# A change to a kernel

A Trainium2 kernel in raw Bass. Each change is traced through the code before it is run; then its result is given, and at the end why.

## The inputs

From the reference program:

~~~python
D_MODEL = 1024
BATCH = 1
SEQ = 512
DEPTH = 2
CHUNK = 64
MEM_LEN = 256
N_MIXERS = 2
N_A = (DEPTH + 1) // 2
N_B = DEPTH // 2
D_LRU = D_MODEL // 2
LRU_BLOCKS = 8
LRU_BLK = D_LRU // LRU_BLOCKS
CONV_WIDTH = 4
LRU_C = 8.0
FOX_HEADS = 8
FOX_HD = 64
FOX_WIDTH = FOX_HEADS * FOX_HD
Q_BLOCK = 128
XA_HEADS = 4
XA_HD = 128
XA_WIDTH = XA_HEADS * XA_HD
D_FF = 4 * D_MODEL
EPS = 1e-6
NEG_INF = -1e30
D_RWKV = D_MODEL // 2
HEAD_SIZE = 64
N_HEADS = D_RWKV // HEAD_SIZE
D_DECAY_LORA = max(32, int(round(1.8 * D_MODEL ** 0.5 / 32)) * 32)
D_AAA_LORA = max(32, int(round(1.8 * D_MODEL ** 0.5 / 32)) * 32)
D_MV_LORA = max(32, int(round(0.7 * D_MODEL ** 0.5 / 32)) * 32)
D_GATE_LORA = max(32, int(round(0.6 * D_MODEL ** 0.8 / 32)) * 32)
D_POOL = D_MODEL // 2
POOL_WINDOWS = (2, 4, 8, 16)
N_POOL_GROUPS = len(POOL_WINDOWS)
POOL_GROUP = D_POOL // N_POOL_GROUPS
D_FF_2 = ((8 * D_MODEL // 3 + 255) // 256) * 256
N_IN = N_SHIFT + D_POOL + 2 * D_MODEL
def setup_inputs(seed=0):
    out = dict(first_inputs(seed))
    for name, value in second_inputs(seed + 1).items():
        if name != "x":
            out[name + "_2"] = value
    return out
def setup_inputs(seed=0):
    import zlib
    import numpy as np
    out = dict(_drawn_inputs(seed))
    spreads = {}
    factors = {'norm_mem': 8.0,
     'xa_q_gain': 8.0,
     'xa_k_gain': 8.0,
     'b_rgate': 8.0,
     'b_igate': 8.0,
     'fox_q_gain': 8.0,
     'fox_k_gain': 8.0,
     'norm1_g_2': 3.423,
     'v_down_2': 5.148,
     'mu_v_2': 8.0,
     'w_up_2': 8.0,
     'a0_2': 8.0,
     'a_up_2': 3.713,
     'v0_2': 41.435,
     'v_up_2': 5.525,
     'k_k_2': 35.336,
     'k_a_2': 5.481,
     'r_k_2': 2.855,
     'lnx_g_2': 7.761,
     'lnx_b_2': 64.0,
     'pool_scale_2': 5.754,
     'norm2_g_2': 7.276}
    for name, (base, spread) in spreads.items():
        noise = np.random.default_rng([zlib.crc32(name.encode()), seed]).standard_normal(out[name].shape)
        drawn = base * np.exp(spread * noise) if base else spread * noise
        out[name] = __import__('jax').numpy.asarray(drawn.astype(out[name].dtype))
    for name, factor in factors.items():
        out[name] = (out[name] * factor).astype(out[name].dtype)
    return out
~~~

## The kernel

This version passes the check below. Parts that the changes do not touch are left out, as marked.

~~~python
from contextlib import ExitStack
import concourse.bass as bass
from concourse import mybir
F32 = mybir.dt.float32
F32R = mybir.dt.float32r
ALU = mybir.AluOpType
ACT = mybir.ActivationFunctionType
AX = mybir.AxisListType
P = 128
D = 1024
T = 512
KT = D // P
# ... lines 13 to 21 left out
SLAB = 256
BANKS = 8
# ... lines 24 to 42 left out
def vector_rows():
    tiles = [
# ... lines 45 to 60 left out
class Plan:
    def __init__(self):
        self.job = {}
        self.slab = {}
# ... lines 65 to 67 left out
    def add(self, *key):
        assert key not in self.job, key
        self.job[key] = self.n
        self.n += 1
# ... lines 72 to 74 left out
    def slab_jobs(self, name, layer, s, blocks):
        self.slab[name, layer, s] = len(self.last)
        for b in range(blocks):
            self.add(name, layer, s, b)
        self.last.append(self.n - 1)
    def lin(self, name, layer, slabs, blocks=2):
        for s in range(slabs):
            self.slab_jobs(name, layer, s, blocks)
# ... lines 83 to 88 left out
    def mixed(self, name, layer, slabs, blocks, other, other_layer, first):
        for s in range(slabs):
            self.slab_jobs(name, layer, s, blocks)
# ... lines 92 to 94 left out
    def attend(self, name, layer, units):
        for i in range(units + VALUES):
            if i < units:
                self.add(name + "_s", layer, i)
            if TURN <= i < units + TURN:
                self.add(name + "_t", layer, i - TURN)
            if i >= VALUES:
                self.add(name + "_o", layer, i - VALUES)
    def walk(self):
        for t in range(KT):
# ... lines 105 to 140 left out
        for l in range(2):
# ... lines 142 to 232 left out
                    self.lin(name, (l, p), 1)
            self.lin("wo2", l, 4)
            self.add("ms", 5 + 2 * l)
            self.add("rb", 5 + 2 * l)
            for c, n in enumerate(CHUNKS2):
# ... lines 238 to 245 stand in the diff
            self.add("outT", i)
class Seq:
    def __init__(self, eng, sem):
        self.eng, self.sem, self.n = eng, sem, 0
    def mark(self, ins):
        self.n += 1
        ins.then_inc(self.sem, 1)
    def step(self, ins):
        self.mark(ins)
        self.settle()
    def settle(self):
        self.eng.wait_ge(self.sem, self.n)
def program(nc, d, out):
    plan = Plan()
    J = plan.job
    VEC = vector_rows()
    ctx = ExitStack()
    with ctx:
        def sb(name, shape, dt=F32, at=None):
            return (at or ctx).enter_context(nc.sbuf_tensor(name, shape, dt))
        def sem(name):
            return ctx.enter_context(nc.semaphore(name))
        psum = ctx.enter_context(nc.psum_tensor("psum", [P, BANKS, 512], F32))
        xT = sb("xT", [P, KT, T])
        raw = sb("raw", [P, 2, KT, SLAB])
        whi = sb("whi", [P, 2, KT, SLAB], F32R)
        wlo = sb("wlo", [P, 2, KT, SLAB], F32R)
# ... lines 273 to 292 left out
        gmod = sb("gmod", [P, 4, 8])
        omm = sb("omm", [P, 31])
        nsp = sb("nsp", [P, 4])
        tiny = sb("tiny", [P, 8, 8])
        gq8 = sb("gq8", [P, 2])
        stat = sb("stat", [P, 3, 2 * RING])
# ... lines 299 to 305 stand in the diff
        hl = sb("hl", [P, KT, T], F32R, e)
        e.close()
        ho = sb("ho", [P, 2 * KT * T])
        e = ExitStack()
        mh = sb("mh", [P, KT, T], F32R, e)
        ml = sb("ml", [P, KT, T], F32R, e)
        e.close()
        mo = sb("mo", [P, 2 * KT * T])
# ... lines 314 to 326 left out
        B = 4 * T
# ... lines 328 to 332 left out
        memT = carve(rest, 0, KT, MEM)
# ... lines 334 to 337 left out
        n_rstd = carve(rest, B + 5 * T, T)
        n_val = carve(rest, B + 6 * T, 3, T)
        f_t = carve(rest, B, 2, T)
        f_v = carve(rest, B + 2 * T, 2, T)
        ada = carve(rest, B + 9 * T, 2, KT, ADA_COLS)
        ada_acc = carve(rest, B + 9 * T + 2 * KT * ADA_COLS, N_MOD)
# ... lines 344 to 397 left out
        o_val = carve(ho, 0, KT, T)
        o_tok = carve(mo, 0, NT, D)
        made = {}
        def S(name):
            if name not in made:
                made[name] = ctx.enter_context(nc.semaphore(name))
            return made[name]
# ... lines 405 to 414 left out
        hi_done = S("hi_done")
        raw_used = S("raw_used")
        written = S("written")
        bank_read = [S(f"bank_read{i}") for i in range(BANKS)]
# ... lines 419 to 425 left out
        def bank(job):
            return psum[:, job % BANKS, :]
        def ready(eng, job, more=0):
            eng.wait_ge(written, job + 1 + more)
        def evacuated(eng, job, more=0):
            eng.wait_ge(bank_read[job % BANKS], job // BANKS + 1 + more)
        def vals(ni):
            return KT * sum(n not in RAW_NORMS for n in range(ni))
# ... lines 434 to 466 left out
        def _(sp):
# ... lines 468 to 474 left out
            def slab(g, src, K=KT, n=SLAB, more=0):
                if g >= 2:
                    sp.wait_ge(raw_used, g - 1 + more)
                sp.dma_start(raw[:, g % 2, 0:K, 0:n], src).then_inc(landed[g % 2], 16)
            def lin(name, layer, w, col, slabs=2):
                for s in range(slabs):
                    slab(plan.slab[name, layer, s], cols(w)[:, :, col + s * SLAB:col + (s + 1) * SLAB])
# ... lines 482 to 506 left out
            for l in range(2):
# ... lines 508 to 516 left out
                for p in range(4):
# ... lines 518 to 522 left out
                    for name in ("pa", "pb"):
                        slab(plan.slab[name, (l, p), 0],
                             cols(d[{"pa": "proj_a_2", "pb": "proj_b_2"}[name]][l])[:, :, p * SLAB:(p + 1) * SLAB], K=4)
                lin("wo2", l, d["w_out_2"][l], 0, 4)
                wg, wd = d["w_gu_2"][l], d["w_down_2"][l]
                for c in range(2):
                    g0 = plan.slab["fg", (l, c, 0), 0]
# ... lines 530 to 533 left out
                    for i in range(4):
                        slab(g0 + 8 + i, cols(wd)[:, c * KT:(c + 1) * KT, i * SLAB:(i + 1) * SLAB])
                for i in range(3):
                    g0 = plan.slab["fg", (l, 2, i), 0]
                    slab(g0, cols(wg)[:, :, 2 * D + i * SLAB:2 * D + (i + 1) * SLAB])
                    slab(g0 + 1, cols(wg)[:, :, 2 * D + D_FF2 + i * SLAB:2 * D + D_FF2 + (i + 1) * SLAB])
                for i in range(4):
                    slab(plan.slab["fd", (l, 2), i], cols(wd)[:, 16:22, i * SLAB:(i + 1) * SLAB], K=6)
# ... lines 542 to 547 left out
        def _(pool):
# ... lines 549 to 596 left out
            pool.sem_inc(hid_done, 2)
            pool.sem_inc(ada_done, 16)
            per = N_MOD // ADA_COLS // CHUNKS1
            for l in range(2):
# ... lines 601 to 613 left out
                n0 = l * CHUNKS1 * per
                for c in loop(pool, CHUNKS1):
                    for s in range(per):
                        pool.wait_ge(ada_done, 8 * (n0 + s) + 8 + c * (8 * per))
# ... lines 618 to 655 left out
        def _(act):
            q = Seq(act, S("act_seq"))
            def hi(g, c=0, slabs=0, last=None, jobs=0):
                if g >= len(plan.last):
                    return
                act.wait_ge(landed[g % 2], 16 * (g // 2 + 1) + 8 * slabs * c)
                if g >= 2:
                    act.wait_ge(written, (plan.last[g - 2] if last is None else last) + 1 + jobs * c)
                act.activation(whi[:, g % 2, :, :], raw[:, g % 2, :, :], ACT.Copy).then_inc(hi_done, 1)
            def free(ins, job):
                ins.then_inc(bank_read[job % BANKS], 1)
            def evac(name, layer, dest, slabs=range(2), n=T, func=ACT.Copy, high=True):
                for s in slabs:
                    if high:
                        hi(plan.slab[name, layer, s] + 1)
                    for b in range(2):
                        j = J[name, layer, s, b]
                        ready(act, j)
                        free(act.activation(dest(2 * s + b), bank(j)[:, 0:n], func), j)
            def evac_tokens(name, layer, dest, tiles, slabs=range(2), high=True):
                for s in slabs:
                    if high:
                        hi(plan.slab[name, layer, s] + 1)
                    for b in range(tiles):
                        j = J[name, layer, s, b]
                        ready(act, j)
                        free(act.activation(dest[:, b, s * SLAB:(s + 1) * SLAB], bank(j)[:, 0:SLAB], ACT.Copy), j)
            def norm_squares(ni, tiles=range(KT)):
                for t in tiles:
                    x_ready(act, ni, t)
                    if t >= 3:
                        act.wait_ge(S("norm_added"), 7 * ni + max(1, t - 3))
                    act.activation(n_sq[:, t % 3, :], xT[:, t, :], ACT.Square).then_inc(S("norm_sq"), 1)
            def norm_root(ni):
# ... lines 690 to 697 stand in the diff
            def raw_hi(ni, gain, tiles):
                for t in tiles:
                    x_ready(act, ni, t)
                    act.activation(hh[:, t, :], xT[:, t, :], ACT.Copy, scale=gain(t)).then_inc(S("norm_hi"), 1)
            def squares(sq, tiles):
                for i, x in enumerate(tiles):
                    act.activation(sq[:, i, :], x, ACT.Square).then_inc(S("head_sq"), 1)
            def roots(rs, l, first, n=T):
                for i in range(4):
                    j = J["hn", l, first + i]
                    ready(act, j)
                    free(act.activation(rs[:, i, :], bank(j)[:, 0:n], ACT.Sqrt, bias=epst[:, 0:1]), j)
            def attention(name, l, units, base, parts, cols, o):
                for i in range(units + STORE):
                    if i < units:
# ... lines 713 to 715 left out
                        for s, (dst, src, scale) in enumerate(parts(i)):
                            c = 2 * (i % RING) + s
                            ins = act.activation(dst, src, ACT.Exp, bias=stat[:, 0, c:c + 1], scale=scale,
# ... lines 719 to 739 left out
            for t in range(MT_):
                q.mark(act.activation(mem_sq, mem_tok[:, t, :], ACT.Square, accum_out=tiny[:, 0, t:t + 1]))
                q.settle()
            act.activation(tiny[:, 1, 0:2], tiny[:, 0, 0:2], ACT.Sqrt, scale=1.0 / D, bias=epst[:, 0:1])\
               .then_inc(S("mem_root"), 1)
            hi(0)
# ... lines 746 to 749 left out
            for l in range(2):
                def mem_high(m):
                    for t in range(KT):
                        act.activation(mh[:, t, m * MEM:(m + 1) * MEM], memT[:, t, :], ACT.Copy,
                                       scale=V("norm_mem", 8 * m + t)).then_inc(S("mem_hi"), 1)
                if l == 0:
# ... lines 756 to 760 left out
                    hi(1)
# ... lines 762 to 770 left out
                    hi(plan.slab["u", 0, 0])
                    roots(m_rs, 0, 0, MEM)
                    norm_hi(0)
# ... lines 774 to 779 left out
                    act.activation(cact[:, :], vec[:, VEC["c_2"][0]:VEC["c_2"][0] + 8], ACT.Silu).then_inc(S("c_act"), 1)
# ... lines 781 to 785 left out
                    hi(plan.slab["gate", l, 1] + 1)
# ... lines 787 to 791 left out
                    for t in range(4):
                        for dst, name, b in ((RB, "rgate", "b_rgate"), (IB, "igate", "b_igate")):
                            j = J[name, t]
                            ready(act, j)
                            free(act.activation(dst[:, t, :], bank(j), ACT.Sigmoid, bias=V(b, t)), j)
# ... lines 797 to 805 left out
                else:
                    norm_squares(2)
                    norm_root(2)
                    norm_hi(2)
# ... lines 810 to 812 left out
                    hi(plan.slab["f", l, 0] + 1)
                    act.wait_ge(S("forget_x"), 1)
                    q.mark(act.activation(fbuf[0:FOX_H, 1, :], fbuf[0:FOX_H, 0, :], ACT.Abs))
                    q.settle()
# ... lines 817 to 820 left out
                    for name in ("xq", "q", "k", "v"):
# ... lines 822 to 828 left out
                        hi(plan.slab[name, l, 1] + 1)
# ... lines 830 to 860 left out
                for s in range(5):
                    if s < 4:
                        hi(plan.slab["wo", l, s] + 1)
# ... lines 864 to 866 left out
                def mlp1(cc, c):
                    g0 = plan.slab["up", (l, cc), 0]
                    for i in range(8):
                        if cc == 0:
                            hi(g0 + i + 1)
# ... lines 872 to 875 left out
                        for b in range(2) if i < 4 else ():
                            m, j = 2 * i + b, J["up", (l, cc), i, b]
                            evacuated(act, j, 2 * c)
                            act.activation(mh[:, m, :], f_t[:, m % 2, :], ACT.Square).then_inc(hid_hi, 1)
# ... lines 880 to 882 left out
            for l in range(2):
# ... lines 884 to 911 left out
                for name, dst, b0 in (("lw", SG, "w0_2"), ("la", X2, "a0_2")) + ((("lv", BON, "v0_2"),) if l else ()):
                    for t in range(4):
# ... lines 914 to 916 left out
                        free(act.activation(dst[:, t, :], bank(j), ACT.Sigmoid, bias=b), j)
# ... lines 918 to 930 left out
                hi(plan.slab["r2", l, 1] + 1)
                for b in range(2):
                    own_part("r2", 1, b, c0 + 2 + b, R2[:, 2 + b, :])
                hi(plan.slab["v2", l, 1])
# ... lines 935 to 937 left out
                hi(plan.slab["z", l, 0])
# ... lines 939 to 999 left out
                for m in range(NT):
# ... lines 1001 to 1009 left out
                    if m == 0:
                        own_part("v2", 1, 1, c0 + 11, v_dst[:, 3, :])
                        hi(plan.slab["z", l, 1])
# ... lines 1013 to 1033 left out
                    if m == 2:
                        hi(plan.slab["g0", (l, 0), 0])
# ... lines 1036 to 1043 left out
                hi(plan.slab["g1", (l, 0), 0])
# ... lines 1045 to 1050 left out
                free(act.activation(hn[:, 0, :], bank(j)[:, 0:32], ACT.Sqrt, bias=epst[:, 1:2]), j)
# ... lines 1052 to 1054 left out
                for p in range(4):
                    for i, name in enumerate(("g0", "g1")):
                        if (p, name) == (0, "g0"):
                            continue
                        hi(plan.slab[name, (l, p), 0] + 1)
# ... lines 1060 to 1070 left out
                    for name in ("pa", "pb"):
                        hi(plan.slab[name, (l, p), 0] + 1)
                ready(act, J["g1", (l, 3), 0, 1])
                for t in range(KT):
# ... lines 1075 to 1077 left out
                for s in range(5):
                    if s < 4:
                        hi(plan.slab["wo2", l, s] + 1)
                    else:
                        act.activation(rtok[:, 1, :], rtok[:, 1, :], ACT.Sqrt)
                    for t in (2 * s - 2, 2 * s - 1) if s else ():
                        x_ready(act, ni, t)
                        act.activation(mh[:, t, :], xT[:, t, :], ACT.Copy, scale=gmod[:, 2 * l + 1, t:t + 1])\
                           .then_inc(S("raw_hi"), 1)
                    if s:
                        norm_squares(ni, (2 * s - 2, 2 * s - 1))
                j = J["ms", ni]
                ready(act, j)
                free(act.activation(rtok[:, 0, :], bank(j)[:, 0:NT], ACT.Sqrt, bias=epst[:, 0:1]), j)
                hi(plan.slab["fg", (l, 0, 0), 0] + 1)
# ... lines 1093 to 1119 stand in the diff
                    for i in range(4):
                        hi(plan.slab["fd", (l, c), i] + 1)
                        if c == 2 and i:
                            norm_squares(6 + 2 * l, (2 * i - 2, 2 * i - 1))
                norm_squares(6 + 2 * l, (6, 7))
# ... lines 1125 to 1130 left out
        def _(dve):
            q = Seq(dve, S("dve_seq"))
            def free(ins, job):
                ins.then_inc(bank_read[job % BANKS], 1)
            def f32(x):
                return x.bitcast(F32)
            def lo(g, more=0):
                if g >= len(plan.last):
                    return
                dve.wait_ge(hi_done, g + 1 + more)
                dve.tensor_tensor(wlo[:, g % 2, :, :], raw[:, g % 2, :, :], f32(whi[:, g % 2, :, :]), ALU.subtract)\
                   .then_inc(raw_used, 1)
            def lows(name, layer, slabs):
                for s in slabs if type(slabs) is list else range(slabs):
                    lo(plan.slab[name, layer, s] + 1)
            def norm_sums(ni, tiles=range(1, KT)):
                for t in tiles:
# ... lines 1148 to 1152 left out
                        dve.tensor_tensor(n_acc, n_acc, n_sq[:, t % 3, :], ALU.add).then_inc(S("norm_added"), 1)
            def norm(ni, gain, shift=None, slab=None):
                evacuated(dve, J["ms", ni])
                q.mark(dve.reciprocal(n_rstd, n_rs))
                if slab is not None:
# ... lines 1158 to 1165 stand in the diff
                        if ni < 8:
                            dst = n_val[:, t % 3, :]
                        else:
                            dst = o_val[:, t, :]
                        dve.scalar_tensor_tensor(dst, xT[:, t, :], gain(t), n_rstd, ALU.mult, ALU.mult)\
                           .then_inc(S("norm_val"), 1)
                    if t >= 1 and ni < 8:
                        s = t - 1
                        dve.wait_ge(S("norm_hi"), 8 * ni + s + 1)
                        if shift:
                            b = mod[:, shift[0], shift[1] + s:shift[1] + s + 1]
                            dve.scalar_tensor_tensor(hl[:, s, :], n_val[:, s % 3, :], b, f32(hh[:, s, :]),
                                                     ALU.add, ALU.subtract).then_inc(S("norm_lo"), 1)
                        else:
                            dve.tensor_tensor(hl[:, s, :], n_val[:, s % 3, :], f32(hh[:, s, :]), ALU.subtract)\
                               .then_inc(S("norm_lo"), 1)
            def raw_lo(ni, gain, tiles):
                for t in tiles:
                    dve.wait_ge(S("norm_hi"), 8 * ni + t + 1)
                    dve.scalar_tensor_tensor(hl[:, t, :], xT[:, t, :], gain(t), f32(hh[:, t, :]), ALU.mult, ALU.subtract)\
                       .then_inc(S("norm_lo"), 1)
            def head_norm(rs, l, first, i, parts, n=T):
                evacuated(dve, J["hn", l, first + i])
                q.mark(dve.reciprocal(rs[:, i, 0:n], rs[:, i, 0:n]))
                q.settle()
                for out, x, gain, r in parts:
                    ins = dve.scalar_tensor_tensor(out, x, gain, rs[r, i, 0:n], ALU.mult, ALU.mult)
                ins.then_inc(S("head_done"), 1)
            every = slice(0, P)
            def softplus_tail(x, e, s, u, p, dst, scale):
                q.mark(dve.tensor_scalar(u, e, 2.0, None, ALU.add))
                q.settle()
                q.mark(dve.reciprocal(u, u))
                q.settle()
                q.mark(dve.tensor_tensor(s, e, u, ALU.mult))
                q.settle()
                q.mark(dve.tensor_tensor(u, s, s, ALU.mult))
                q.settle()
                q.mark(dve.tensor_scalar(p, u, 1.0 / 19, None, ALU.mult))
                for k in range(17, 1, -2):
                    q.settle()
                    q.mark(dve.scalar_tensor_tensor(p, p, 1.0 / k, u, ALU.add, ALU.mult))
                q.settle()
                q.mark(dve.scalar_tensor_tensor(p, p, 1.0, s, ALU.add, ALU.mult))
                q.mark(dve.tensor_scalar(u, x, 0.0, scale, ALU.max, ALU.mult))
                q.settle()
                ins = dve.scalar_tensor_tensor(dst, p, 2.0 * scale, u, ALU.mult, ALU.add)
                q.mark(ins)
                q.settle()
            def adaln(l):
# ... lines 1216 to 1220 left out
                for i, name in enumerate(("norm1_g_2", "norm2_g_2")):
                    c = VEC[name][0] + 8 * l
                    q.mark(dve.scalar_tensor_tensor(gmod[:, 2 * l + i, :], mod[:, l, 8 + 24 * i:16 + 24 * i], 1.0,
                                                    vec[:, c:c + 8], ALU.add, ALU.mult))
                q.mark(dve.tensor_copy(shc[:, l, :, 0], mod[:, l, 24:32]))
                q.mark(dve.memset(rtok[:, :, :], 1.0))
                q.settle()
                q.mark(dve.tensor_tensor(shc[:, l, :, 1], mod[:, l, 24:32], f32(shc[:, l, :, 0]), ALU.subtract))
                q.mark(dve.tensor_tensor(shc[:, l, :, 2], mod[:, l, 24:32], mod[:, l, 24:32], ALU.subtract))
                q.settle()
            def attention(name, l, units, base, width, scale, probs, o):
                for i in range(units + STORE):
                    if i < units:
# ... lines 1234 to 1239 left out
                        if scale != 1.0:
                            q.mark(ins)
                            q.settle()
                            ins = dve.tensor_scalar(stat[:, 0, c:c + parts], stat[:, 0, c:c + parts], scale, None, ALU.mult)
                        ins.then_inc(S("att_max"), 1)
                    if 1 <= i <= units:
# ... lines 1246 to 1249 left out
                        q.settle()
# ... lines 1251 to 1265 left out
            for t in range(KT):
# ... lines 1267 to 1281 left out
            q.settle()
# ... lines 1283 to 1285 left out
            q.settle()
# ... lines 1287 to 1289 left out
            lo(0)
            dve.wait_ge(s_const, 4)
            for l in range(2):
                def mem_low(m):
                    ms = slice(m * MEM, (m + 1) * MEM)
                    for t in range(KT):
# ... lines 1296 to 1313 left out
                if l == 0:
# ... lines 1315 to 1319 left out
                    q.settle()
                    for s in range(2):
# ... lines 1322 to 1326 left out
                        for j in range(1, 4):
                            q.settle()
# ... lines 1329 to 1359 left out
                else:
# ... lines 1361 to 1379 left out
                    dve.sem_inc(S("forget_end"), 1)
# ... lines 1381 to 1417 left out
                def mlp1(cc, c):
                    g0, n0, a0 = plan.slab["up", (l, cc), 0], 32 * l + 8 * cc, 256 * l + 64 * cc + 16
                    for i in range(8):
# ... lines 1421 to 1436 left out
                        for b in range(2):
                            if i < 4:
                                m, j = 2 * i + b, J["up", (l, cc), i, b]
                                ready(dve, j, 16 * c)
                                dve.wait_ge(hid_done, n0 + m + 1 + 8 * c)
# ... lines 1442 to 1445 left out
                                dve.wait_ge(S("hidden_sq"), n0 + m + 1 + 8 * c)
                                dve.wait_ge(hid_hi, n0 + m + 1 + 8 * c)
# ... lines 1448 to 1456 left out
            for l in range(2):
# ... lines 1458 to 1598 left out
                for m in range(NT):
                    level_left(m, 0)
                    if m == 0:
                        keys_scaled()
                        lo(plan.slab["z", l, 0])
# ... lines 1604 to 1614 left out
                    if m == 0:
                        before_part("v2", 1, 1, V("mu_shift_2", m0 + 11), v_dst[:, 3, :])
                        evacuated(dve, J["v2", l, 1, 1])
                        if l:
                            q.mark(dve.tensor_tensor(V2, V2, VD, ALU.subtract))
                            evacuated(dve, J["lv", l, 3])
                            q.settle()
                    level_right(m, 2)
                    if m == 0 and l:
                        q.mark(dve.tensor_tensor(V2, V2, BON, ALU.mult))
                        q.settle()
# ... lines 1626 to 1632 left out
                    if m == 0 and l:
                        q.mark(dve.tensor_tensor(V2, V2, VD, ALU.add))
                        q.settle()
                    if m == 0:
                        dve.sem_inc(S("values"), 1)
# ... lines 1638 to 1645 left out
                    if m == 0:
                        lo(plan.slab["z", l, 1])
                    if m == 2:
                        lo(plan.slab["g0", (l, 0), 0])
# ... lines 1650 to 1658 left out
                lo(plan.slab["g1", (l, 0), 0])
                evacuated(dve, J["gvar", l])
                dve.reciprocal(hn[:, 1, :], hn[:, 0, :]).then_inc(S("gn_inv"), 1)
                for t in range(6):
# ... lines 1663 to 1675 left out
                    q.settle()
# ... lines 1677 to 1679 left out
                for p in range(4):
                    for name in ("g0", "g1") if p else ("g1",):
                        lo(plan.slab[name, (l, p), 0] + 1)
# ... lines 1683 to 1689 left out
                    for i, name in enumerate(("pa", "pb")):
                        lo(plan.slab[name, (l, p), 0] + 1)
# ... lines 1692 to 1700 left out
                for t in range(KT):
# ... lines 1702 to 1704 left out
                def raw_gated(t):
                    dve.wait_ge(S("raw_hi"), 8 * l + t + 1)
                    dve.scalar_tensor_tensor(ml[:, t, :], xT[:, t, :], gmod[:, 2 * l + 1, t:t + 1], f32(mh[:, t, :]),
                                             ALU.mult, ALU.subtract).then_inc(S("raw_lo"), 1)
                for s in range(4):
                    lo(plan.slab["wo2", l, s] + 1)
# ... lines 1711 to 1717 left out
                        norm_sums(ni, range(max(1, 2 * s - 2), 2 * s))
                raw_gated(6)
                raw_gated(7)
                norm_sums(ni, (6, 7))
                evacuated(dve, J["ms", ni])
# ... lines 1723 to 1759 stand in the diff
                    for i in range(4):
                        lo(plan.slab["fd", (l, c), i] + 1)
                        for b in range(2):
                            j, t = J["fd", (l, c), i, b], 2 * i + b
                            ready(dve, j)
# ... lines 1765 to 1774 left out
        def _(pe):
            todo = [0]
            def start(*key, c=0, jobs=0):
                j = J[key]
                assert j == todo[0], (key, j, todo)
                todo[0] += 1
                if j >= BANKS:
                    pe.wait_ge(bank_read[j % BANKS], j // BANKS + (jobs // BANKS) * c)
                return bank(j)
            def done(ins):
                ins.then_inc(written, 1)
            def three(out, whi_, wlo_, xhi, xlo, first, last):
# ... lines 1787 to 1793 stand in the diff
                def tile(p, b, k):
                    w = (slice(0, P), g % 2, k, slice(b * P, (b + 1) * P))
                    ins = three(p[:, 0:n], whi[w], wlo[w], xh[:, k, 0:n], xl[:, k, 0:n], k == 0, k == K - 1)
                    if k == K - 1:
                        done(ins)
                if before:
                    banks = [start(name, layer, s, b, c=c, jobs=jobs) for b in range(blocks)]
# ... lines 1801 to 1806 stand in the diff
                    p = start(name, layer, s, b, c=c, jobs=jobs)
                    for k in range(K):
                        tile(p, b, k)
            def linear_tokens(name, layer, s, operand, tiles):
                g = plan.slab[name, layer, s]
                pe.wait_ge(raw_used, g + 1)
                xh, xl = operand
                for b in range(tiles):
                    p = start(name, layer, s, b)
                    for k in range(KT):
                        t = slice(b * P, (b + 1) * P)
                        wh, wl = whi[:, g % 2, k, :], wlo[:, g % 2, k, :]
                        pe.matmul(p[:, 0:SLAB], xh[:, k, t], wh, start=(k == 0), stop=False)
                        pe.matmul(p[:, 0:SLAB], xl[:, k, t], wh, start=False, stop=False)
                        ins = pe.matmul(p[:, 0:SLAB], xh[:, k, t], wl, start=False, stop=(k == KT - 1))
# ... lines 1822 to 1826 left out
            def normed(ni):
                return lambda k: pe.wait_ge(S("norm_lo"), 8 * ni + k + 1)
# ... lines 1829 to 1853 left out
            for t in range(KT):
# ... lines 1855 to 1872 left out
            for l in range(2):
# ... lines 1874 to 1877 left out
                if l == 0:
                    for s in range(2):
                        linear("memk", 0, s, mem_operand[0], n=MEM,
                               before=None if s else lambda k: pe.wait_ge(S("mem_lo"), k + 1))
# ... lines 1882 to 1885 left out
                    for name in ("u", "xq"):
                        for s in range(2):
                            linear(name, l, s, h, before=normed(0) if name == "u" and s == 0 else None)
                    linear("gate", l, 0, h)
                    head_means(0, 4, mean_128, x_sq)
                    linear("gate", l, 1, h)
# ... lines 1892 to 1898 left out
                    for s in range(2):
                        linear("memk", 1, s, mem_operand[1], n=MEM)
                    for s in range(2):
                        linear_tokens("memv", 1, s, mem_operand[1], MT_)
                else:
                    linear("f", l, 0, h, before=normed(2), blocks=1)
                    means = [mean_128, mean_128, mean_64, mean_64]
                    for g, name in enumerate(("xq", "q", "k", "v")):
                        for s in range(2):
                            if name == "v":
                                linear_tokens("v", l, s, h, NT)
                            else:
                                linear(name, l, s, h)
# ... lines 1912 to 1959 left out
                for s in range(4):
                    linear("wo", l, s, y, before=mixer_out if s == 0 else None)
                def mlp1(cc, c):
                    n0 = 32 * l + 8 * cc
                    for s in range(4):
                        linear("up", (l, cc), s, h, before=normed(2 * l + 1) if (cc, s) == (0, 0) else None, c=c, slabs=8, jobs=16)
                        if (cc, s) == (0, 0):
                            mean_square(2 * l + 1)
                    for s in range(4):
                        linear("down", (l, cc), s, y, c=c, slabs=8, jobs=16,
                               before=(lambda k: pe.wait_ge(hid_done, n0 + k + 3 + 8 * c)) if s == 0 else None)
# ... lines 1971 to 1974 left out
            for l in range(2):
# ... lines 1976 to 1978 left out
                linear("lat", l, 0, h, before=normed(4 + 2 * l))
                linear("gl1", l, 0, h, blocks=1)
# ... lines 1981 to 2192 left out
                for m in range(NT):
                    level_left(m, 0)
                    if m == 0:
                        linear("v2", l, 1, h, only=0)
# ... lines 2197 to 2202 left out
                    if m == 0:
                        linear("v2", l, 1, h, only=1)
# ... lines 2205 to 2239 left out
                    if m:
                        linear("z", l, (m - 1) // 2, h, only=(m - 1) % 2)
# ... lines 2242 to 2248 left out
                linear("z", l, m // 2, h, only=m % 2)
# ... lines 2250 to 2256 left out
                linear("g0", (l, 0), 0, h)
# ... lines 2258 to 2272 left out
                for b in range(4):
                    if b:
                        linear("g0", (l, b), 0, h)
                    linear("g1", (l, b), 0, h)
# ... lines 2277 to 2280 left out
                    linear("pa", (l, b), 0, y, K=4, before=lambda k: pe.wait_ge(S("ya_lo"), 4 * l + k + 1))
                    linear("pb", (l, b), 0, (mh[:, 4:8, :], ml[:, 4:8, :]), K=4,
                           before=lambda k: evacuated(pe, J["pool", l, k]))
                for s in range(4):
                    linear("wo2", l, s, h, before=(lambda k: pe.wait_ge(S("mixed_lo"), 8 * l + k + 1)) if s == 0 else None)
                ni = 5 + 2 * l
                norm_banks = start("ms", ni), start("rb", ni)
                def raw_tile(k):
# ... lines 2289 to 2293 left out
                        done(ins)
                    if k == 7:
                        pe.wait_ge(S("norm_factor"), l + 1)
                        for b in range(NT):
                            ins = pe.matmul(norm_banks[1][:, b * P:(b + 1) * P], rtok[:, 1, b:b + 1].to_broadcast([P, P]), ident[:, :],
# ... lines 2299 to 2318 stand in the diff
            mean_square(8)
            pe.wait_ge(S("norm_val"), vals(NORMS))
            for i in range(8):
                p = start("outT", i)
                for t in range(4):
# ... lines 2324 to 2346 left out
~~~

## The check

Each version is built for the chip and then run in the instruction-level simulator with its race detector on. The run must end, and the outputs must be finite and agree with the reference within bounds. A version can fail by a data race, a semaphore race, a deadlock, NaN or inf, wrong values, a read of memory that it has not written, or a refusal by the build. The simulator fills memory that was never written with NaN and refuses most reads of bytes that still belong to an earlier tile.

## Change 1, to the kernel above

~~~diff
--- before.py
+++ after.py
@@ -238,8 +238,10 @@
                 for i in range(n // 2):
                     self.lin("fg", (l, c, i), 1)
                     if (c, i) == (0, 0):
-                        self.add("fb", l)
+                        self.add("fb", l, 0)
                     self.lin("fu", (l, c, i), 1)
+                    if (c, i) == (0, 0):
+                        self.add("fb", l, 1)
                 self.lin("fd", (l, c), 4)
         self.add("ms", 8)
         for i in range(8):
@@ -299,7 +301,7 @@
         PC = sb("PC", [P, 4, T // CH])
         shc = sb("shc", [P, 2, KT, 3], F32R)
         rtok = sb("rtok", [P, 2, NT])
-        fbias = sb("fbias", [P, 2])
+        fbias = sb("fbias", [P, 2, 2])
         hn = sb("hn", [P, 2, 32])
         e = ExitStack()
         hh = sb("hh", [P, KT, T], F32R, e)
@@ -690,8 +692,8 @@
                 j = J["ms", ni]
                 ready(act, j)
                 free(act.activation(n_rs, bank(j), ACT.Sqrt, bias=epst[:, 0:1]), j)
-            def norm_hi(ni, shift=None):
-                for t in range(KT):
+            def norm_hi(ni, shift=None, tiles=range(KT)):
+                for t in tiles:
                     act.wait_ge(S("norm_val"), vals(ni) + t + 1)
                     b = mod[:, shift[0], shift[1] + t:shift[1] + t + 1] if shift else 0.0
                     act.activation(hh[:, t, :], n_val[:, t % 3, :], ACT.Identity, bias=b).then_inc(S("norm_hi"), 1)
@@ -1093,27 +1095,33 @@
                 j = J["rb", ni]
                 ready(act, j)
                 free(act.activation(n_rstd, bank(j), ACT.Copy), j)
-                norm_hi(ni, (l, 24))
+                norm_hi(ni, (l, 24), range(4))
+                ready(act, J["fb", l, 0])
+                hi(plan.slab["fu", (l, 0, 0), 0] + 1)
+                norm_hi(ni, (l, 24), range(4, KT))
+                for b in range(2):
+                    act.wait_ge(S("gate_bias"), 2 * l + 1)
+                    act.activation(f_t[:, b, :], f_t[:, b, :], ACT.Silu, bias=fbias[:, 0, b:b + 1])\
+                       .then_inc(S("first_gate"), 1)
+                ready(act, J["fb", l, 1])
                 def gated(c, i):
                     g, n0 = plan.slab["fg", (l, c, i), 0], 64 + 22 * l + 8 * c
                     if (c, i) != (0, 0):
                         hi(g + 1)
-                    for b in range(2):
-                        m, j = 2 * i + b, J["fg", (l, c, i), 0, b]
-                        if (c, i) == (0, 0):
-                            evacuated(act, j)
-                            act.wait_ge(S("gate_bias"), l + 1)
-                            act.activation(f_t[:, m % 2, :], f_t[:, m % 2, :], ACT.Silu, bias=fbias[:, b:b + 1])\
-                               .then_inc(S("first_gate"), 1)
-                        else:
+                        for b in range(2):
+                            m, j = 2 * i + b, J["fg", (l, c, i), 0, b]
                             ready(act, j)
                             act.wait_ge(hid_done, n0 + m + 1)
                             free(act.activation(f_t[:, m % 2, :], bank(j), ACT.Silu), j)
-                    hi(g + 2)
+                        hi(g + 2)
                     for b in range(2):
                         m, j = 2 * i + b, J["fu", (l, c, i), 0, b]
                         evacuated(act, j)
+                        if (c, i) == (0, 0):
+                            act.wait_ge(S("first_up"), 2 * l + b + 1)
                         act.activation(mh[:, m, :], f_v[:, m % 2, :], ACT.Copy).then_inc(hid_hi, 1)
+                    if (c, i) == (0, 0):
+                        hi(g + 2)
                 for c, n in enumerate(CHUNKS2):
                     for i in range(n // 2):
                         gated(c, i)
@@ -1158,8 +1166,10 @@
                     lo(slab)
                 q.settle()
                 norm_apply(ni, gain, shift)
-            def norm_apply(ni, gain, shift=None):
+            def norm_apply(ni, gain, shift=None, between=None):
                 for t in range(KT + 1):
+                    if between:
+                        between(t)
                     if t < KT:
                         if 3 <= t and ni < 8:
                             dve.wait_ge(S("norm_lo"), 8 * ni + t - 2)
@@ -1723,37 +1733,52 @@
                 dve.reciprocal(rtok[:, 1, :], rtok[:, 0, :]).then_inc(S("norm_factor"), 1)
                 lo(plan.slab["fg", (l, 0, 0), 0] + 1)
                 evacuated(dve, J["rb", ni])
-                norm_apply(ni, lambda t: gmod[:, 2 * l + 1, t:t + 1], (l, 24))
-                def gated(c, i):
-                    g, n0 = plan.slab["fg", (l, c, i), 0], 64 + 22 * l + 8 * c
-                    if (c, i) == (0, 0):
+                def bias_of(x):
+                    j = J["fb", l, x]
+                    ready(dve, j)
+                    q.mark(dve.tensor_copy(fbias[:, x, :], bank(j)[:, 0:4:2]))
+                    q.settle()
+                    free(dve.tensor_tensor(fbias[:, x, :], fbias[:, x, :], bank(j)[:, 1:4:2], ALU.add), j)
+                    evacuated(dve, j)
+                    dve.sem_inc(S("gate_bias"), 1)
+                def first_gates(t):
+                    if t == 4:
                         for b in range(2):
                             j = J["fg", (l, 0, 0), 0, b]
                             ready(dve, j)
                             free(dve.tensor_tensor(f_t[:, b, :], n_rstd, bank(j), ALU.mult), j)
-                        j = J["fb", l]
-                        ready(dve, j)
-                        q.mark(dve.tensor_copy(fbias[:, :], bank(j)[:, 0:4:2]))
-                        q.settle()
-                        free(dve.tensor_tensor(fbias[:, :], fbias[:, :], bank(j)[:, 1:4:2], ALU.add), j)
-                        evacuated(dve, j)
-                        dve.sem_inc(S("gate_bias"), 1)
-                    else:
+                        bias_of(0)
+                        lo(plan.slab["fu", (l, 0, 0), 0] + 1)
+                norm_apply(ni, lambda t: gmod[:, 2 * l + 1, t:t + 1], (l, 24), first_gates)
+                def gated(c, i):
+                    g, n0 = plan.slab["fg", (l, c, i), 0], 64 + 22 * l + 8 * c
+                    if (c, i) != (0, 0):
                         lo(g + 1)
-                    lo(g + 2)
+                        lo(g + 2)
                     for b in range(2):
                         m, j = 2 * i + b, J["fu", (l, c, i), 0, b]
                         if (c, i) == (0, 0):
-                            dve.wait_ge(S("first_gate"), 2 * l + b + 1)
-                        else:
-                            evacuated(dve, J["fg", (l, c, i), 0, b])
+                            ready(dve, j)
+                            free(dve.tensor_tensor(f_v[:, b, :], n_rstd, bank(j), ALU.mult), j)
+                            continue
+                        evacuated(dve, J["fg", (l, c, i), 0, b])
                         ready(dve, j)
                         dve.wait_ge(hid_done, n0 + m + 1)
                         free(dve.tensor_tensor(f_v[:, m % 2, :], f_t[:, m % 2, :], bank(j), ALU.mult), j)
+                    if (c, i) == (0, 0):
+                        bias_of(1)
+                        dve.wait_ge(S("gate_bias"), 2 * l + 2)
+                        for b in range(2):
+                            evacuated(dve, J["fu", (l, 0, 0), 0, b])
+                            dve.wait_ge(S("first_gate"), 2 * l + b + 1)
+                            dve.scalar_tensor_tensor(f_v[:, b, :], f_v[:, b, :], fbias[:, 1, b:b + 1], f_t[:, b, :],
+                                                     ALU.add, ALU.mult).then_inc(S("first_up"), 1)
                     for b in range(2):
                         m, j = 2 * i + b, J["fu", (l, c, i), 0, b]
                         dve.wait_ge(hid_hi, n0 + m + 1)
                         dve.tensor_tensor(ml[:, m, :], f_v[:, m % 2, :], f32(mh[:, m, :]), ALU.subtract).then_inc(hid_done, 1)
+                    if (c, i) == (0, 0):
+                        lo(g + 2)
                 for c, n in enumerate(CHUNKS2):
                     for i in range(n // 2):
                         gated(c, i)
@@ -1787,7 +1812,8 @@
                 pe.matmul(out, whi_, xhi, start=first, stop=False)
                 pe.matmul(out, whi_, xlo, start=False, stop=False)
                 return pe.matmul(out, wlo_, xhi, start=False, stop=last)
-            def linear(name, layer, s, operand, K=KT, blocks=2, n=T, before=None, c=0, slabs=0, jobs=0, only=None):
+            def linear(name, layer, s, operand, K=KT, blocks=2, n=T, before=None, c=0, slabs=0, jobs=0, only=None,
+                       beside=None):
                 g = plan.slab[name, layer, s]
                 pe.wait_ge(raw_used, g + 1 + slabs * c)
                 xh, xl = operand
@@ -1801,6 +1827,8 @@
                     for k in range(K):
                         before(k)
                         for b in range(blocks):
+                            if beside and k:
+                                beside(k - 1, b)
                             tile(banks[b], b, k)
                     return
                 for b in range(blocks) if only is None else [only]:
@@ -2299,20 +2327,28 @@
                                             start=True, stop=True)
                         done(ins)
                     pe.wait_ge(S("raw_lo"), 8 * l + k + 1)
-                linear("fg", (l, 0, 0), 0, y, before=raw_tile)
-                p, g = start("fb", l), plan.slab["fg", (l, 0, 0), 0]
-                for b in range(2):
-                    for k in range(KT):
+                def biased(x, before):
+                    name, j = ("fg", "fu")[x], J["fb", l, x]
+                    g, bias = plan.slab[name, (l, 0, 0), 0], bank(j)
+                    def bias_tile(k, b):
                         w = (slice(0, P), g % 2, k, slice(b * P, (b + 1) * P))
-                        pe.matmul(p[:, 2 * b:2 * b + 2], whi[w], shc[:, l, k, 0:2], start=(k == 0), stop=False)
-                        ins = pe.matmul(p[:, 2 * b:2 * b + 2], wlo[w], shc[:, l, k, 0:3:2], start=False, stop=(k == KT - 1))
-                done(ins)
+                        if (k, b) == (0, 0):
+                            pe.wait_ge(bank_read[j % BANKS], j // BANKS)
+                        pe.matmul(bias[:, 2 * b:2 * b + 2], whi[w], shc[:, l, k, 0:2], start=((k, b) == (0, 0)), stop=False)
+                        return pe.matmul(bias[:, 2 * b:2 * b + 2], wlo[w], shc[:, l, k, 0:3:2], start=False,
+                                         stop=((k, b) == (KT - 1, 1)))
+                    linear(name, (l, 0, 0), 0, y, before=before, beside=bias_tile)
+                    start("fb", l, x)
+                    bias_tile(KT - 1, 0)
+                    done(bias_tile(KT - 1, 1))
+                biased(0, raw_tile)
+                biased(1, lambda k: None)
                 n0 = 64 + 22 * l
                 for c, n in enumerate(CHUNKS2):
                     for i in range(n // 2):
                         if (c, i) != (0, 0):
-                            linear("fg", (l, c, i), 0, h)
-                        linear("fu", (l, c, i), 0, h, before=normed(ni) if (c, i) == (0, 0) else None)
+                            linear("fg", (l, c, i), 0, h, before=normed(ni) if (c, i) == (0, 1) else None)
+                            linear("fu", (l, c, i), 0, h)
                     for s in range(4):
                         linear("fd", (l, c), s, y, K=n,
                                before=(lambda k: pe.wait_ge(hid_done, n0 + 8 * c + k + 3)) if s == 0 else None)
~~~

### Trace

1. Hunks, in diff order.
 - Plan: job `("fb", l)` becomes `("fb", l, 0)` after `fg` and `("fb", l, 1)` after the first `fu`.
 - SBUF: `fbias` goes from [P, 2] to [P, 2, 2], 8 bytes more per partition.
 - ACT `norm_hi`: gains `tiles`.
 - ACT MLP: `norm_hi` is split 0-3 and 4-7; `hi(plan.slab["fu", (l, 0, 0), 0] + 1)` sits between; gates move ahead of `gated`; a `first_up` wait is added; the trip (0, 0) ends with `hi(g + 2)`.
 - DVE `norm_apply`: gains the hook `between(t)`.
 - DVE MLP: `bias_of(x)`, and `first_gates` at t = 4 with `lo(plan.slab["fu", (l, 0, 0), 0] + 1)`; the first up product uses `n_rstd` and `fbias[:, 1]`; the trip (0, 0) ends with `lo(g + 2)`.
 - PE `linear`: gains `beside`.
 - PE: `biased(0)` and `biased(1)` interleave bias matmuls with the tiles; `normed(ni)` moves to `fg` (0, 1).

2. Job order. Let ms = n. Then rb = n+1, fg = n+2 and n+3, fb0 = n+4, fu = n+5 and n+6, fb1 = n+7, and fg(0,1) = n+8 and n+9. On PE, `linear` starts n+2 and n+3, `biased` then starts n+4, and the second call starts n+5, n+6, n+7. The assertion `j == todo[0]` holds. The matmuls that call `done` are issued in the same order: block 0 at k = 7, block 1 at k = 7, then the bias. This closes.

3. Does a bias tile write its bank before the bank is free? `bias_tile(0, 0)` runs at k = 1 and waits `bank_read[j % BANKS]` for `j // BANKS`. For fb0 the earlier owner is n-4, wo2 slab 2 block 0; for fb1 it is n-1, wo2 slab 3 block 1. Both are freed by work that does not need this job. The wait closes it.

4. Do two accumulation groups in one bank spoil each other? Columns 0:2 and 2:4 share it. Only `(k, b) == (0, 0)` has `start`, so the bits are cleared once. The first write to 2:4 finds clear bits and overwrites; later writes add. The Trainium skill's PSUM page gives this as a working idiom for disjoint columns. The last matmul is (7, 1), whose completion counts the job. Closed.

5. Can the hook deadlock? At t = 4, DVE has issued `norm_val` for tiles 0-3 and consumed `norm_hi` for 0-2. ACT `norm_hi(..., range(4))` needs only those four values, then fb0. PE reaches fb0 using `raw_lo` and the norm factor, both issued earlier. DVE then waits at `lo` for `hi_done`, which ACT supplies after fb0. ACT tiles 4-7 follow once DVE goes on. No cycle.

6. Is `whi` of the fg slab overwritten while fb0 still reads it? Let g be slab `fg (l,0,0)`. `lin` gives each name one slab, so fu = g+1 and fg(0,1) = g+2. `hi(g+2)` writes slot g % 2, and `plan.last[g]` is n+3, which does not cover fb0. The line `ready(act, J["fb", l, 0])` covers it. Similarly slot (g+1) % 2 is read by fb1, and ACT has `ready(act, J["fb", l, 1])` before any later `hi(g+3)`. Closed.

7. How often is each slab converted? The kept line `hi(plan.slab["fg", (l, 0, 0), 0] + 1)` converts g+1. The added `hi(plan.slab["fu", (l, 0, 0), 0] + 1)` converts g+1+1 = g+2. `gated(0, 0)` then ends with `hi(g + 2)`, where `g = plan.slab["fg", (l, c, i), 0]`: g+2 again. `gated(0, 1)` has its g equal to g+2 and converts g+3 and g+4. So g+2 is converted twice, and nothing is skipped. The old code did it once.

8. DVE mirrors this: `lo(fg + 1)` is g+1, `first_gates` issues `lo(g+2)`, the end of `gated(0, 0)` issues `lo(g + 2)`, and `gated(0, 1)` issues g+3 and g+4. `raw_used` therefore reads g+3 after the first `lo(g+2)` and g+4 after the second, before slab g+3 has any low part.

9. Is the second conversion ordered against PE? ACT issues it after both `mh[:, m, :]` copies of the first trip. Its waits are `landed[g % 2]` at the old value and `written >= n+4`, both long met. PE for fg(0,1) waits `raw_used >= g+3`, met by the first `lo`. Its banks are those of n and n+1 (ms and rb), already evacuated, and `normed(ni)` follows the norm, which does not wait for the second `hi`. PE thus reads `whi[:, g % 2, ...]` after `biased(1)`, while ACT rewrites the same bytes. No wait runs either way. The second `lo` likewise rewrites `wlo[:, g % 2]` under PE's reads.

10. Is the source still stable? SP's slab g+4 goes to `raw[:, g % 2]` and waits `raw_used >= (g+4) - 1 = g+3`. The first `lo(g+2)` meets this. The DMA then writes `raw` while the second `hi` and `lo` read it, unordered. The values can be those of slab g+4 while PE still wants g+2. This is a second race on the same mistake.

11. Downstream, `linear("fu", (l, 0, 1))` waits `raw_used >= g+4`, met by the duplicate, so it may read `wlo` before `lo(g+3)` writes it. `lo(g+3)` itself waits `hi_done >= g+4`, met by the second `hi(g+2)`. These are further unordered accesses, later than step 9.

12. Does the dropped `evacuated(act, j)` for fg matter? ACT reads `f_t` after `gate_bias >= 2l+1`. DVE raises this after waiting for fb0's evacuation, issued behind the `f_t` products and a `settle`. The Trainium skill describes VectorE's queue as strict FIFO, so this is a weaker suspicion than step 9 and needs no verdict.

13. Other operands: `tensor_copy` and `tensor_tensor` read PSUM with at most one PSUM tensor input; `scalar_tensor_tensor` on `f_v`, `fbias`, `f_t` is all SBUF fp32. `first_up` reaches 2l+b+1 before each ACT copy. Legal and ordered.

14. Neither duplicate can block, so no hang precedes the overlap. The forecast is unordered access on `whi`, `wlo` and `raw` in layer 0's first gated trip, reported as a data race; wrong values and disturbed counts would come behind it.

Verdict before the run: it fails with a data race (chance of passing: 4 in 100).

### Result

The version failed with a data race.

~~~text
RaceCondition: Single-core race (core 0)
READ(raw) without proper synchronization with prior op WRITE(raw) that updates slab_landed1 to 1040, but this READ only waited on slab_landed1 >= 1024. The prior op is SDMA packets on HWDGE queue of SP (qSPDynamicHW) engines 0,1,2,3,4,5,6,7,8,9,10,11,12,13,14,15 (#164 on engine 0).
Prior Instruction I-368 :  SP DMACopy wait:S[raw_used]>=128 out=[dt.float32@raw_set+2048:[[4096, 128], [256, 8], [1, 256]]] in=[dt.float32@in_w_gu_2_set+512:[[5632, 128], [720896, 8], [1, 256]]] queue=qSPDynamicHW mode=Copy oob_is_err=True cce_op=AluOpType.bypass single_packet=False ant_dge_precooked=True  update:S[slab_landed1]+=16
Current Instruction I-2847 : ACT Activation wait:S[written]>=729 out=[dt.float32r@whi_set+2048:[[4096, 128], [1, 2048]]] in=[dt.float32@raw_set+2048:[[4096, 128], [1, 2048]], 0, 1, 0] func=ActivationFunctionType.Copy  update:S[hi_done]++1
~~~

## Trying a fix

Step 10 found it. The wait `slab_landed1 >= 1024` belongs to slab 127, which is g+2 with g = 125; 1040 is slab 129, issued at `raw_used` >= 128. I-2847 is the second `hi(g + 2)`. One conversion per engine must remain; the earlier pair is the change's purpose.

~~~diff
--- before.py
+++ after.py
@@ -1121,6 +1121,4 @@
                             act.wait_ge(S("first_up"), 2 * l + b + 1)
                         act.activation(mh[:, m, :], f_v[:, m % 2, :], ACT.Copy).then_inc(hid_hi, 1)
-                    if (c, i) == (0, 0):
-                        hi(g + 2)
                 for c, n in enumerate(CHUNKS2):
                     for i in range(n // 2):
@@ -1778,6 +1776,4 @@
                         dve.wait_ge(hid_hi, n0 + m + 1)
                         dve.tensor_tensor(ml[:, m, :], f_v[:, m % 2, :], f32(mh[:, m, :]), ALU.subtract).then_inc(hid_done, 1)
-                    if (c, i) == (0, 0):
-                        lo(g + 2)
                 for c, n in enumerate(CHUNKS2):
                     for i in range(n // 2):
~~~

Each slab is converted once per engine again, so `hi_done` and `raw_used` reach g+3 before trip (0, 1) and g+5 after its two slabs. The early `hi` follows fb0, and `hi(g+3)` follows fb1, so both slots are free. The remaining risk is a fault the first one hid: the dropped `evacuated(act, j)`, which relies on VectorE completion order, or the two bias column groups sharing one `start`. Both look sound. Chance of passing: 85 in 100.

The patched version passed the check.

The run confirms that the two trailing calls were the fault and that the single early conversions suffice in the simulator; the patched version was not run on a chip. The patch cures the fault: it adds no wait and gives up no part of the change, since both conversions inside the norm remain. The two deletions were tested only together. The printed lines show no third duplicate to mend.

## Why change 1 failed

The code's own rule decides the case: each slab gets one `hi` and one `lo`, because every `raw_used` increment tells SP that one more slab of the ring has been consumed. Before the change, `gated(0, 0)` alone converted g+2, so the count matched the slabs.

A chip would be exposed too: the DMA can replace `raw` before or during the second conversion, and `whi` and `wlo` are rewritten while TensorE may still need the slab (not run).

The trace in hindsight. Steps 7 and 8 decided it by finding the slab converted twice on each engine, and step 10 gave the reported pair. Step 9 put the overlap on `whi` first, while the message names `raw`; the faults of steps 9 and 11 share the cause, and the patched version lacks them. Step 12 left open the dropped `evacuated(act, j)` before the read of `f_t`; the patched version keeps that form, so the simulator accepts it, which settles nothing about the chip. Steps 3 and 5 rested partly on left-out lines for the release of the `wo2` banks and for the norm factor.

To carry over. When a change moves a slab conversion earlier in a counted ring, list the slab number of every `hi` and `lo` call in order and check that each appears once. An extra consumer increment frees a slot too early for the DMA and for later readers.
